# A change to a kernel

A Trainium2 kernel in Tile. Each change is traced through the code before it is run; then its result is given, and at the end why.

## The inputs

From the reference program:

~~~python
D_MODEL = 1024
BATCH = 1
SEQ = 512
DEPTH = 1
D_MIX = D_MODEL
HEAD_SIZE = 64
RWKV_DIM = D_MIX // 2
RWKV_HEADS = RWKV_DIM // HEAD_SIZE
POOL_DIM = D_MIX - RWKV_DIM
POOL_WINDOWS = (2, 4, 8, 16)
POOL_GROUPS = len(POOL_WINDOWS)
POOL_GROUP_DIM = POOL_DIM // POOL_GROUPS
DECAY_LORA = max(32, int(round(1.8 * D_MODEL ** 0.5 / 32)) * 32)
AAA_LORA = max(32, int(round(1.8 * D_MODEL ** 0.5 / 32)) * 32)
GATE_LORA = max(32, int(round(0.6 * D_MODEL ** 0.8 / 32)) * 32)
N_DIR = 2
RWKV_IN = 3 * RWKV_DIM + N_DIR * DECAY_LORA + N_DIR * AAA_LORA + GATE_LORA
D_IN = RWKV_IN + POOL_DIM
RWKV_SPLITS = (RWKV_DIM, 2 * RWKV_DIM, 3 * RWKV_DIM,
               3 * RWKV_DIM + N_DIR * DECAY_LORA,
               3 * RWKV_DIM + N_DIR * DECAY_LORA + N_DIR * AAA_LORA)
GN_EPS = 64e-5
RMS_EPS = 1e-5
N_KEYS = 128
N_EXPERTS = N_KEYS * N_KEYS
PEER_HEADS = 8
PEER_TOPK = 16
PEER_QDIM = 256
PEER_KHALF = PEER_QDIM // 2
PEER_BLOCK = 128
CHUNK = 64
N_PREV_CHUNKS = 8
def setup_inputs(seed=0):
    out = dict(first_inputs(seed))
    for name, value in second_inputs(seed + 1).items():
        if name != "x":
            out[name + "_2"] = value
    return out
def setup_inputs(seed=0):
    import zlib
    import numpy as np
    out = dict(_drawn_inputs(seed))
    spreads = {}
    factors = {'k_k': 3.299,
     'ln_x_w': 3.224,
     'ln_x_b': 3.119,
     'n1_g_2': 5.155,
     'n2_g_2': 5.327,
     'rel_bias_2': 4.732,
     'n3_g_2': 7.283,
     'nf_g_2': 2.781}
    for name, (base, spread) in spreads.items():
        noise = np.random.default_rng([zlib.crc32(name.encode()), seed]).standard_normal(out[name].shape)
        drawn = base * np.exp(spread * noise) if base else spread * noise
        out[name] = __import__('jax').numpy.asarray(drawn.astype(out[name].dtype))
    for name, factor in factors.items():
        out[name] = (out[name] * factor).astype(out[name].dtype)
    return out
~~~

## The kernel

This version passes the check below. Parts that the changes do not touch are left out, as marked.

~~~python
import math
from contextlib import ExitStack
import concourse.bass as bass
import concourse.tile as tile
from concourse import mybir
from concourse._compat import with_exitstack
F32 = mybir.dt.float32
F32R = mybir.dt.float32r
I32 = mybir.dt.int32
U32 = mybir.dt.uint32
AF = mybir.ActivationFunctionType
ALU = mybir.AluOpType
AX = mybir.AxisListType
PSUM = bass.MemoryType.PSUM
T = 512
D = 1024
KD = 8
NH = 8
CH = 64
LAM = math.exp(-0.5)
VEC = [
    ("norm1_w", 8), ("norm2_w", 8), ("norm_f_w", 8), ("n1_g_2", 8), ("n2_g_2", 8), ("n3_g_2", 8),
# ... lines 23 to 25 left out
VOFF = {}
# ... lines 27 to 30 left out
NVEC = _o
C_BO, C_CEN, C_MX, C_ML, C_RSF, C_I2, C_E32, C_M16, C_IND = 0, 128, 256, 384, 448, 960, 1024, 1056, 1088
NCST = 1090
def flip(ap):
    dims = [list(q) for q in ap.ap]
    step, n = dims[-1]
    dims[-1] = [-step, n]
    return bass.AP(tensor=ap.tensor, offset=ap.offset + step * (n - 1), ap=dims)
@with_exitstack
def tile_two_blocks(ctx: ExitStack, tc: tile.TileContext, a: dict, out: bass.AP):
    nc = tc.nc
    V, S, G, PE = nc.vector, nc.scalar, nc.gpsimd, nc.tensor
    def mk(c, name, bufs, space=None, side=None):
        kw = dict(space=space) if space is not None else {}
        return c.enter_context(tc.tile_pool(name=name, bufs=bufs, side=side, reuse_waits="tile", **kw))
    const = mk(ctx, "const", 1)
    ident = const.tile([128, 128], F32, name="ident")
    vec = const.tile([128, NVEC], F32, name="vec")
    nc.sync.dma_start(vec, a["vec"])
    ones = const.tile([128, 128], F32, name="ones")
    table = const.tile([128, 1], F32, name="table")
    V.memset(ones, 1.0)
    def vv(name, j):
        o = VOFF[name] + j
        return vec[:, o:o + 1]
    def split_r(hi, lo, src, eng):
        S.activation(hi, src, AF.Copy)
        eng.tensor_sub(lo, src, hi)
    nb = mk(ctx, "nb", 2)
    def scaled_split(hi, lo, x, g, eng=None):
        S.activation(hi, x, AF.Copy, scale=g)
        (eng or V).scalar_tensor_tensor(lo, x, g, hi, op0=ALU.mult, op1=ALU.subtract)
    def add_squares(acc, pool, tag, x, k, scale=1.0, bufs=None, eng=None):
        if k == 0:
            S.activation(acc, x, AF.Square, scale=scale)
            return
        sq = pool.tile([128, D if bufs else T], F32, tag=tag, name="sq", bufs=bufs)[:, :T]
        S.activation(sq, x, AF.Square, scale=scale)
        (eng or V).tensor_add(acc, acc, sq)
    def total(ps, *accs):
        for t in range(4):
            for n, acc in enumerate(accs):
                PE.matmul(ps[:, t:t + 1], acc[:, t * 128:(t + 1) * 128], ones[:, 0:1], start=n == 0,
                          stop=n == len(accs) - 1)
        return ps
    def inv_rms(ps, eps, mean=1.0 / D):
        ms = nb.tile([128, 4], F32, tag="ms", name="ms")
        V.tensor_scalar(ms, ps[:, :4], mean, eps, op0=ALU.mult, op1=ALU.add)
        S.activation(ms, ms, AF.Sqrt)
        rs = nb.tile([128, 4], F32, tag="rs", name="rs", bufs=3)
        V.reciprocal(rs, ms)
        return rs
    def spread(ps, rs, pool):
        for t in range(4):
            PE.matmul(ps[:, t * 128:(t + 1) * 128], rs[:, t:t + 1].to_broadcast([128, 128]), ident,
                      start=True, stop=True)
        rb = pool.tile([128, T], F32, tag="rb", name="rb")
        S.activation(rb, ps, AF.Copy)
        return rb
    class Lin:
        def __init__(self, pool, w, kd, loeng=None, bufs=3, rbufs=None, part=KD, k0=0):
            self.pool, self.w, self.kd, self.loeng, self.bufs = pool, w, kd, loeng or G, bufs
            self.rbufs, self.part, self.k0 = rbufs or bufs, part, k0
            self.parts = [(k, min(part, kd - k)) for k in range(0, kd, part)]
            self.ready = {}
        def load(self, *fs):
            for p, f in [(p, f) for p in range(len(self.parts)) for f in fs]:
                k0, n = self.parts[p]
                raw = self.pool.tile([128, self.part, 128], F32, tag="wraw", name="wraw", bufs=self.rbufs)
                nc.sync.dma_start(raw[:, :n], self.w[f, :, self.k0 + k0:self.k0 + k0 + n, :])
                hi = self.pool.tile([128, self.part, 128], F32R, tag="whi", name="whi", bufs=self.bufs)
                lo = self.pool.tile([128, self.part, 128], F32R, tag="wlo", name="wlo", bufs=self.bufs)
                split_r(hi[:, :n], lo[:, :n], raw[:, :n], self.loeng)
                self.ready[f, p] = (hi, lo)
        def mm(self, ps, f, xh, xl, m=128):
            if (f, 0) not in self.ready:
                self.load(f)
            n, last = 0, 3 * self.kd - 1
            for p, (k0, nk) in enumerate(self.parts):
                hi, lo = self.ready.pop((f, p))
                for w_, x_ in ((hi, xl), (lo, xh), (hi, xh)):
                    for k in range(nk):
                        PE.matmul(ps, w_[:, k, :m], x_[:, k0 + k, :], start=n == 0, stop=n == last)
                        n += 1
        def mm_rows(self, tiles, xh, xl):
            for _, f in tiles:
                if (f, 0) not in self.ready:
                    self.load(f)
            for p, (k0, nk) in enumerate(self.parts):
                got = [self.ready.pop((f, p)) for _, f in tiles]
                for k in range(nk):
                    for (ps, _), (hi, lo) in zip(tiles, got):
                        for n, (w_, x_) in enumerate(((hi, xl), (lo, xh), (hi, xh))):
                            PE.matmul(ps, w_[:, k, :], x_[:, k0 + k, :], start=k0 + k + n == 0,
                                      stop=k0 + k == self.kd - 1 and n == 2)
    dram = ctx.enter_context(tc.tile_pool(name="dram", bufs=1, space=bass.MemoryType.DRAM))
    xdram = a["xT"].rearrange("(k p) t -> p k t", p=128)
    x1_d = dram.tile([128, KD, T], F32, name="x1_d")
    cx1 = ctx.enter_context(ExitStack())
    with ExitStack() as c1:
        pooled_d = dram.tile([4, 128, T], F32, name="pooled_d")
        gate_d = dram.tile([4, 128, T], F32, name="gate_d")
        ppb = mk(c1, "ppb", 2, PSUM)
        ppf = mk(c1, "ppf", 2, PSUM)
        ppi = mk(c1, "ppi", 1, PSUM)
# ... lines 136 to 138 left out
        def psb(p=ppb):
            return p.tile([128, 512], F32, tag="ps", name="ps")
        cst = lw.tile([128, NCST], F32, name="cst")
        bones = cst[:, C_BO:C_BO + 128]
        ident2 = cst[:, C_I2:C_I2 + 64]
        lora = lw.tile([128, 2, T], F32, name="lora")
        mu = lw.tile([128, 16], F32, name="mu")
        V.tensor_add(mu, vec[:, VOFF["mu0"]:VOFF["mu0"] + 16], vec[:, VOFF["mu1"]:VOFF["mu1"] + 16])
        V.tensor_scalar(mu, mu, -1.0, 1.0, op0=ALU.mult, op1=ALU.add)
        oma = lw.tile([128, 4], F32, name="oma")
        V.tensor_scalar(oma, vec[:, VOFF["k_a"]:VOFF["k_a"] + 4], -1.0, 1.0, op0=ALU.mult, op1=ALU.add)
        nkk_ = lw.tile([128, 4], F32, name="nkk_")
# ... lines 151 to 155 left out
        hi = hp_.tile([128, KD, T], F32R, name="hi")
        lo = hp_.tile([128, KD, T], F32R, name="lo")
        pad = hp_.tile([128, T + 2], F32, name="pad")
# ... lines 159 to 162 left out
        with ExitStack() as c3:
            xp = mk(c3, "xp", 2)
            for k in range(KD):
                xk = xp.tile([128, T], F32, tag="xk", name="xk", bufs=4)
                nc.sync.dma_start(xk, xdram[:, k, :])
                if k == 0:
                    lin.load(*order[:2])
                    acc = xp.tile([128, T], F32, name="acc", bufs=1)
# ... lines 171 to 178 left out
        def shifted(ps, f, dst, m=128):
            V.tensor_mul(pad[:m, 1:T + 1], ps[:m, :], rb1[:m])
            S.activation(dst, pad[:m, 1:T + 1], AF.Copy, scale=mu[:m, f:f + 1])
            V.scalar_tensor_tensor(dst, pad[:m, 0:T], vv("mu0", f)[:m], dst, op0=ALU.mult, op1=ALU.add)
            V.scalar_tensor_tensor(dst, pad[:m, 2:T + 2], vv("mu1", f)[:m], dst, op0=ALU.mult, op1=ALU.add)
        sig = [tw.tile([m, T], F32, name=f"sig{m}") for m in (128, 32)]
        def gate():
            for i in range(4):
                gup = tw.tile([128, 2, 128], F32, tag="gup", name="gup", bufs=2)
                nc.sync.dma_start(gup[:, 0, :], a["g_up"][0:128, i * 128:(i + 1) * 128])
                nc.sync.dma_start(gup[:32, 1, :], a["g_up"][128:160, i * 128:(i + 1) * 128])
                pg = psb(ppw)
                PE.matmul(pg, gup[:, 0, :], sig[0], start=True, stop=False)
                PE.matmul(pg, gup[:32, 1, :], sig[1], start=False, stop=True)
                gt = tw.tile([128, T], F32, tag="sh", name="gt", bufs=2)
                S.activation(gt, pg, AF.Copy)
                nc.sync.dma_start(gate_d[i], gt)
        def pooling(g, ps):
            p = tw.tile([128, T + 32], F32, tag="pool0", name="pool0")
# ... lines 198 to 200 left out
            q = tw.tile([128, T + 32], F32, tag="pool1", name="pool1")
            q2 = tw.tile([128, T + 32], F32, tag="pool2", name="pool2")
# ... lines 203 to 207 left out
            ic = tw.tile([128, T], F32, tag="ic", name="ic")
# ... lines 209 to 212 left out
            pw = tw.tile([128, 128], F32, tag="pw", name="pw")
# ... lines 214 to 216 left out
            pl = tw.tile([128, T], F32, tag="sh", name="pl", bufs=2)
# ... lines 218 to 220 left out
        rkv_d = dram.tile([3, 3, 128, T], F32, name="rkv_d")
        def w_in(n):
# ... lines 223 to 230 left out
            if f < 12:
                n, i = "rkv"[f // 4], f % 4
                if i == 0:
                    t = rkv[n, i] = lw.tile([128, T], F32, tag=n, name=n, bufs=3 if n == "v" else 1)
                    shifted(ps, f, t)
                else:
                    t = tw.tile([128, T], F32, tag="sh", name="sh", bufs=2)
                    shifted(ps, f, t)
                    nc.sync.dma_start(rkv_d[f // 4, i - 1], t)
            elif f == 12:
                t = tw.tile([128, T], F32, tag="sh", name="sh", bufs=2)
# ... lines 242 to 245 left out
            elif f < 16:
                m = 128 if f == 14 else 32
                t = tw.tile([128, T], F32, tag="sh", name="sh", bufs=2)
# ... lines 249 to 255 left out
        tp = mk(c1, "tp2", 1)
        yt = {}
        Q = {}
        slots = [None] * 3
        def open_slots(n, side):
            c = c1.enter_context(ExitStack())
            slots[n] = (mk(c, f"slot{n}", 1, side=side), c)
        def c8(ap):
            return ap.rearrange("p (c t) -> p c t", t=64)
        def mm2(ps, w_, x_, start=True, stop=True):
            for j in (0, 64):
                PE.matmul(ps[j:j + 64], w_[j:j + 64], x_[j:j + 64], start=start, stop=stop, tile_position=(j, j))
        def c4(ps):
            return ps.rearrange("p (c t) -> p c t", t=128)
        mlow = cst[:, C_ML:C_ML + 64]
        mx = cst[:, C_MX:C_MX + 128]
        def head_scale(pp, sq, eps):
# ... lines 273 to 276 left out
            rs = tp.tile([128, 2, 8], F32, tag=f"rs{eps is None}", name="rs", bufs=2)
# ... lines 278 to 291 left out
        def front(i):
            pool = slots[i % 3][0]
            qd = Q[i] = {}
            if i:
                for q, n in enumerate("rkv"):
                    rkv[n, i] = lw.tile([128, T], F32, tag=n, name=n, bufs=3 if n == "v" else 1)
                    nc.sync.dma_start(rkv[n, i], rkv_d[q, i - 1])
            rT, kT, vT = rkv["r", i], rkv["k", i], rkv["v", i]
            wup = lw.tile([128, 4, 128], F32, tag="wup", name="wup", bufs=1)
            nc.sync.dma_start(wup, a["wa_up"][i])
            rbo = tp.tile([128, 128], F32, tag="rbo", name="rbo")
            G.tensor_scalar(rbo, bones, vv("r_k", i), None, op0=ALU.mult)
            sq = tp.tile([128, T], F32, tag="e2", name="sq")
            S.activation(sq, kT, AF.Square, scale=vv("k_k", i))
            nkk = tp.tile([128, T], F32, tag="nkk", name="nkk")
# ... lines 307 to 309 left out
            for d in range(2):
                for n, (tag, b) in enumerate((("sg", "w0"), ("at", "a0"))):
                    pz = psb(ppf)
                    PE.matmul(pz, wup[:, d * 2 + n, :], lora[:, n, :], start=True, stop=True)
                    t = tp.tile([128, T], F32, tag=tag, name=tag, bufs=2)
                    S.activation(t, flip(pz) if d else pz, AF.Sigmoid, bias=vv(b, d * 4 + i))
                    sga.append(t)
            gl = qd["gl"] = pool.tile([128, 2, 8, 128], F32, tag="gl", name="gl")
            rr = []
            for d in range(2):
                u = qd[d] = {}
                sg, at = sga[d * 2:d * 2 + 2]
                def fl(ap):
                    return flip(ap) if d else ap
                cs = tp.tile([128, T], F32, tag="e2", name="cs")
                V.tensor_tensor_scan(cs, cst[:, C_RSF:C_RSF + T], sg, 0.0, op0=ALU.mult, op1=ALU.add)
                en = tp.tile([128, T], F32, tag="e3", name="en")
                S.activation(en, cs, AF.Exp, scale=LAM)
                ex = tp.tile([128, 8, 65], F32, tag="e4", name="e4")
                G.memset(ex[:, :, 0:1], 1.0)
                S.activation(ex[:, :, 1:65], c8(cs), AF.Exp, scale=-LAM)
                za = tp.tile([128, 8, 64], F32, tag="za", name="za", bufs=2)
                V.tensor_mul(za, c8(fl(nkk)), ex[:, :, 0:64])
                rd = u["rd"] = pool.tile([128, 8, 128], F32, tag=f"rd{d}", name="rd")
# ... lines 334 to 336 left out
                kb = tp.tile([128, 8, 128], F32, tag="kb", name="kb")
                bt = tp.tile([128, T], F32, tag="bt", name="bt")
# ... lines 339 to 343 left out
                r_ = tp.tile([128, T], F32, tag="sg", name="r_", bufs=2)
                G.tensor_mul(r_, at, fl(rT))
                rr.append(r_)
                x_ = u["x"] = pool.tile([128, 8, 128], F32, tag=f"x{d}", name="x")
                kc = u["kc"] = pool.tile([128, 8, 128], F32, tag=f"kc{d}", name="kc")
                at_ = u["at"] = pool.tile([128, 8, 64], F32, tag=f"at{d}", name="at")
# ... lines 350 to 371 left out
            bon = qd["bon"] = tp.tile([128, T], F32, tag="bon", name="bon", bufs=3)
            V.tensor_mul(bon, pb, vT)
        def invert(i):
            qd = Q[i]
            lc = qd["gl"][:, :, :, 64:128]
            ld = inv.tile([128, 32, 32], F32, tag="ld", name="ld")
# ... lines 378 to 382 left out
            lr = inv.tile([128, 32, 32], F32, tag="lr", name="lr")
            V.transpose(lr.rearrange("p t s -> p s t"), ld.rearrange("p m s -> p s m"))
            lo16 = inv.tile([128, 16, 32], F32, tag="lo16", name="lo16")
            G.tensor_mul(lo16, ld[:, :16, :], mlo[:, None, :].to_broadcast([128, 16, 32]))
            tr = inv.tile([128, 32, 32], F32, tag="tr", name="tr")
            nc.sync.dma_start(tr.rearrange("p t s -> p (t s)"), a["eye32"])
            def blk(t_, r0, nr, c0, ncol, bc=None):
                dims = [list(q) for q in t_.ap]
                step = [32, 1]
                if bc == "r":
                    step[0] = 0
                if bc == "c":
                    step[1] = 0
                return bass.AP(tensor=t_.tensor, offset=t_.offset + r0 * 32 + c0,
                               ap=[dims[0], [16 * 33, 2], [step[0], nr], [step[1], ncol]])
            for n in range(15):
                nt, ns = 15 - n, n + 1
                tm = inv.tile([128, 128], F32, tag="tm", name="tm")
# ... lines 401 to 403 left out
            dt = inv.tile([128, 32, 32], F32, tag="ld", name="dt")
            V.transpose(dt.rearrange("p m t -> p t m"), tr)
            dn = inv.tile([128, 32, 32], F32, tag="lr", name="dn")
            V.transpose(dn.rearrange("p m s -> p s m"), tr.rearrange("p t s -> p s t"))
            th = qd["th"] = slots[i % 3][0].tile([128, 8, 2, 64], F32, tag="th", name="th")
            G.memset(th, 0.0)
            def m3(ps):
                return ps.rearrange("p (m s) -> p m s", s=32)
            def block(q, c0):
                return th[qsl[q], :, :, c0:c0 + 32].rearrange("p c d s -> p d c s")
# ... lines 414 to 418 left out
            p1 = inv.tile([128, 16, 32], F32, tag="lo16", name="p1")
# ... lines 420 to 427 left out
            tn = inv.tile([128, 2, 16, 32], F32, tag="tr", name="tn")
# ... lines 429 to 450 left out
        def solve(i):
# ... lines 452 to 455 left out
            vf = tp.tile([128, T], F32, tag="vf", name="vf")
# ... lines 457 to 487 left out
        def chain(i):
# ... lines 489 to 491 left out
            def out_(c, d, inter):
                n = 7 - c if d else c
                r_ = qd[d]["rd" if inter else "kc"][:, c, 0:64]
                mm2(po[:, n * 64:n * 64 + 64], th[:, c, d, :] if inter else qd["vt"][:, d, c, :],
                    flip(r_) if d else r_, start=not inter and c == 0 and d == 0, stop=inter and c == 7 and d == 1)
# ... lines 497 to 499 left out
            pzs = ppz.tile([128, 2, 2, 64], F32, tag="pz", name="pzs")
# ... lines 501 to 508 left out
        def back(i):
            qd = Q.pop(i)
            po = qd["po"]
            gt = tp.tile([128, T], F32, tag="gt", name="gt")
            nc.sync.dma_start(gt, gate_d[i])
            o = yt[i] = yb.tile([128, T], F32, tag="y", name="y") if i < 3 else tp.tile([128, T], F32, tag="nkk", name="y")
# ... lines 515 to 518 left out
            sq = tp.tile([128, T], F32, tag="vf", name="sq")
# ... lines 520 to 558 left out
        xt = xp.tile([128, KD, T], F32, name="xt")
# ... lines 560 to 562 left out
        def split2(k, src, xh, xl, eng):
            split_r(xh[:, k, :], xl[:, k, :], src, eng)
        def project(k0, n, xh, xl, done=False):
            lin = Lin(wp, a["w_out"], n, bufs=3, part=4, k0=k0)
            for f in range(KD):
                ps = psb(ppw)
                lin.mm(ps, f, xh, xl)
                V.tensor_add(xt[:, f, :], xt[:, f, :], ps)
                if done:
                    scaled_split(hu[:, f, :], lu[:, f, :], xt[:, f, :], vv("norm2_w", f))
                    add_squares(done, wp, "pd", xt[:, f, :], f)
        def operand():
            return [wp.tile([128, 4, T], F32R, tag=n, name=n) for n in ("ph", "pl")]
        ph, pl = operand()
        for k in range(4):
            t = wp.tile([128, T], F32, tag="pd", name="pd")
# ... lines 579 to 590 left out
        hu = xu.tile([128, KD, T], F32R, name="hu")
        lu = xu.tile([128, KD, T], F32R, name="lu")
        sums = wp.tile([128, T], F32, name="sums")
# ... lines 594 to 597 left out
    st_d = dram.tile([NS - LEAD, 128, ND], F32, name="st_d")
    gates_d = dram.tile([ND // TS, 128, 128, TS], F32, name="gates_d")
    hb = mk(ctx, "hb", 1)
    hi = hb.tile([128, KD, T], F32R, name="hi")
    lo = hb.tile([128, KD, T], F32R, name="lo")
    wb = mk(ctx, "wb", 3)
    def blin(w, kd, loeng=None):
        return Lin(wb, w, kd, loeng, bufs=3, rbufs=3)
    with ExitStack() as c1:
        pk = mk(c1, "pk", 1)
        pss = mk(c1, "pss", 2, PSUM)
        htok = pk.tile([128, D], F32, name="htok")
        acc = pk.tile([128, D], F32, name="acc")
        idx = pk.tile([128, 128], I32, name="idx")
        gw = pk.tile([128, 128], F32, name="gw")
        act = pk.tile([128, 128], F32, name="act")
        coef = pk.tile([128, 128], F32, name="coef")
        fence = pk.tile([128, 1], F32, name="fence")
# ... lines 616 to 621 left out
        def u_load(b):
            raw = wb.tile([128, KD, 128], F32, tag="wraw", name="uraw", bufs=3)
            nc.sync.dma_start(raw, a["peer_ut"][b])
            uh = wb.tile([128, KD, 128], F32R, tag="whi", name="uh")
            ul = wb.tile([128, KD, 128], F32R, tag="wlo", name="ul")
            split_r(uh, ul, raw, V)
            uld[b] = (uh, ul)
        def s_block(b):
# ... lines 630 to 635 left out
            ps = pss.tile([128, ND], F32, tag="pss", name="pss")
# ... lines 637 to 641 left out
            st = pk.tile([128, ND], F32, tag="st" if b < LEAD or b >= NS else "sp", name="st",
# ... lines 643 to 648 left out
        def s_again(b):
            st = held[b] = pk.tile([128, ND], F32, tag="st", name="st", bufs=LEAD + 2)
            nc.sync.dma_start(st, st_d[b - LEAD])
        def gather_dma(s, pool):
            if s >= 256:
                return
            tab, i = (a["peer_u"], s) if s < 128 else (a["peer_v"], s - 128)
            r = rows[s] = pool.tile([128, D], F32, tag="row", name="row", bufs=8 if s >= U1 else 5)
            G.indirect_dma_start(out=r, out_offset=None, in_=tab,
                                 in_offset=bass.IndirectOffsetOnAxis(ap=idx[:, i:i + 1], axis=0))
        def gather(s):
            r = rows.pop(s)
            if s < 128:
                V.scalar_tensor_tensor(r, r, 1.0, htok, op0=ALU.mult, op1=ALU.mult, accum_out=act[:, s:s + 1])
                if s == 127:
                    S.activation(coef, act, AF.Gelu)
                    V.tensor_mul(coef, coef, gw)
            else:
                V.scalar_tensor_tensor(acc, r, coef[:, s - 128:s - 127], acc, op0=ALU.mult, op1=ALU.add)
        with ExitStack() as c2:
# ... lines 669 to 672 left out
            io = hp_.tile([128, 128], F32, name="io")
            G.iota(io, pattern=[[1, 128]], base=0, channel_multiplier=0, allow_small_or_imprecise_dtypes=True)
            vals = hp_.tile([128, 4, 8, 2, 16], F32, name="vals")
            ids = hp_.tile([128, 4, 8, 2, 16], U32, name="ids")
            def top16(v_, i_, s_):
                n = s_.shape[-1]
                V.max(v_[:, 0:8], s_)
                V.max_index(i_[:, 0:8], v_[:, 0:8], s_)
                s2 = tp.tile([128, 128], F32, tag="mr", name="mr")
                V.match_replace(s2[:, :n], v_[:, 0:8], s_, -3.0e38)
                V.max(v_[:, 8:16], s2[:, :n])
                V.max_index(i_[:, 8:16], v_[:, 8:16], s2[:, :n])
            with ExitStack() as c3:
                tp = mk(c3, "tp4q", 2)
                np_ = mk(c3, "np4", 3)
                keys = np_.tile([128, 16, 128], F32, name="keys", bufs=1)
# ... lines 689 to 692 left out
                def normed(k):
                    h = np_.tile([128, T], F32, tag="h", name="h")
                    V.scalar_tensor_tensor(h, xt[:, k, :], vv("norm2_w", k), rb2, op0=ALU.mult, op1=ALU.mult)
                    split_r(hi[:, k, :], lo[:, k, :], h, G)
                    pt = ppt.tile([128, 512], F32, tag="pt", name="pt")
                    PE.transpose(pt[:, :128], h[:, ND:], ident)
                    S.activation(htok[:, k * 128:(k + 1) * 128], pt[:, :128], AF.Copy)
                first_ps = [pps.tile([128, 512], F32, tag="ps", name="ps") for n in range(2)]
                lin.mm_rows([(first_ps[f], f) for f in range(2)], hu, lu)
                for f in range(16):
                    if f < 2:
                        ps = first_ps[f]
                    else:
                        ps = pps.tile([128, 512], F32, tag="ps", name="ps")
# ... lines 707 to 709 left out
                    q = tp.tile([128, T], F32, tag="q", name="q")
                    V.tensor_mul(q, ps, rb2)
                    ps = ppt.tile([128, 512], F32, tag="pt", name="ps")
# ... lines 713 to 715 left out
                    s_ = tp.tile([128, 4, 128], F32, tag="s", name="s", bufs=2)
# ... lines 717 to 723 left out
            def route(t, out):
                v_, i_ = vals[:, t], ids[:, t]
                idf = tp.tile([128, 8, 2, 16], F32, tag="idf", name="idf", bufs=1)
                V.tensor_copy(idf, i_)
                cand = tp.tile([128, 8, 80], F32, tag="cand", name="cand", bufs=1)
                def b4(ap, n):
                    return ap[:, :, :, None].to_broadcast([128, 8, ap.shape[2], n])
# ... lines 731 to 735 left out
                top = tp.tile([128, 8, 16], F32, tag="top", name="top", bufs=1)
                pos = tp.tile([128, 8, 16], U32, tag="pos", name="pos", bufs=1)
# ... lines 738 to 740 left out
                ab = tp.tile([128, 2, 8, 16], U32, tag="ab", name="ab", bufs=1)
                V.tensor_scalar(ab[:, 0], pos, 3, None, op0=ALU.logical_shift_right)
                V.tensor_scalar(ab[:, 1], pos, 7, None, op0=ALU.bitwise_and)
                abf = tp.tile([128, 2, 8, 16], F32, tag="abf", name="abf", bufs=1)
                V.tensor_copy(abf, ab)
                ij = tp.tile([128, 2, 8, 16], F32, tag="ij", name="ij", bufs=1)
                late = tp.tile([128, 8, 16], F32, tag="late", name="late", bufs=1)
# ... lines 748 to 754 left out
                gt = tp.tile([128, 8, 16], F32, tag="gt", name="gt", bufs=1)
# ... lines 756 to 758 left out
                e12 = tp.tile([128, 2, 8, 16], F32, tag="e12", name="e12", bufs=1)
                for p in range(2):
                    for hh in range(2):
                        hs_ = slice(hh * 4, hh * 4 + 4)
                        oh = tp.tile([128, 4, 16, 16], F32, tag="oh", name="oh", bufs=2)
# ... lines 764 to 768 left out
                sm = tp.tile([128, 2, 8], F32, tag="sm", name="sm", bufs=1)
# ... lines 770 to 778 left out
                pt = ppt.tile([128, 512], F32, tag="pt", name="pt")
                for n, src in enumerate((e12[:, 0], e12[:, 1], gt)):
                    PE.transpose(pt[:, n * 128:(n + 1) * 128], src.rearrange("p h s -> p (h s)"), ident)
                tr = out[t] = tp.tile([128, 3, 128], F32, tag="gtr", name="gtr", bufs=2)
                S.activation(tr.rearrange("p a t -> p (a t)"), pt[:, :384], AF.Copy)
            done_ = [0, 0]
            def fill(n):
                for _ in range(n):
                    if done_[0] < NS - HOLD:
                        s_block(seq[done_[0]])
                        done_[0] += 1
            def row_u():
                n = done_[1]
                if n < U1:
                    if n + 4 < U1:
                        gather_dma(n + 4, rp)
                    gather(n)
                    done_[1] += 1
            def gates(t, tr, other):
                for hf in range(128 // TS):
                    stg = tp.tile([128, 128, TS], F32, tag="stg", name="stg", bufs=2)
                    for q in range(TS // 8):
                        t0 = hf * TS + q * 8
                        oo = [tp.tile([128, 8, 128], F32, tag=f"o{n}", name=f"o{n}") for n in range(2)]
# ... lines 803 to 807 left out
                        for e in (0, 4):
                            pg = ppg.tile([128, 4, 128], F32, tag="pg", name="pg")
# ... lines 810 to 840 left out
        xt = xbig.tile([128, KD, T], F32, name="xt")
        with ExitStack() as c2:
# ... lines 843 to 845 left out
            pv = [psv.tile([128, 512], F32, name=f"pv{n}") for n in range(6)]
            vld, gld, sp = {}, {}, {}
            def v_dma(b, gates=True):
                raw = vp_.tile([128, D], F32, tag="vraw", name="vraw", bufs=3)
                nc.sync.dma_start(raw, a["peer_v"][b * 128:(b + 1) * 128, :])
                vld[b] = raw
                if b % 4 == 0 and gates:
                    v_gate(b)
            def v_gate(b):
                gt = vp_.tile([128, ND // TS, 4, TS], F32, tag="gate", name="gate")
                nc.sync.dma_start(gt, gates_d[:, :, b:b + 4, :].rearrange("g p b t -> p g b t"))
                for i in range(4):
                    gld[b + i] = gt[:, :, i, :]
            def v_hi(b):
                vh = vp_.tile([128, D], F32R, tag="vh", name="vh")
                S.activation(vh, vld[b], AF.Copy)
                vld[b] = (vld[b], vh)
            def v_lo(b):
                raw, vh = vld[b]
                vl = vp_.tile([128, D], F32R, tag="vl", name="vl")
                V.tensor_sub(vl, raw, vh)
                vld[b] = (vh, vl)
            def g_mul(b):
                st = held[b]
                V.tensor_mul(st.rearrange("p (g t) -> p g t", t=TS), st.rearrange("p (g t) -> p g t", t=TS), gld.pop(b))
            def g_split(b):
                st = held.pop(b)
                gh = gp.tile([128, ND], F32R, tag="gh", name="gh")
                gl = gp.tile([128, ND], F32R, tag="gl", name="gl")
                split_r(gh, gl, st, V)
                sp[b] = (gh, gl)
# ... lines 877 to 879 left out
            def gs(b):
                return U1 + (256 - U1) * sum(cost[:b]) // sum(cost)
# ... lines 882 to 899 left out
            for b in range(128):
# ... lines 901 to 920 left out
                for t in range(NT_):
                    ts_ = slice(t * 128, (t + 1) * 128)
                    for q, (l_, r_) in enumerate(((gl, vh), (gh, vl), (gh, vh))):
                        for e in range(2):
                            PE.matmul(pv[t * 2 + e], l_[:, ts_], r_[:, e * 512:(e + 1) * 512],
                                      start=b == 0 and q == 0, stop=b == 127 and q == 2)
            by_hand.close()
            tok = [gp.tile([128, D], F32, tag="row", name="tok", bufs=8) for _ in range(NT_)]
# ... lines 929 to 931 left out
            gc = gp.tile([128, KD], F32, name="gc", bufs=1)
            of, og = VOFF["norm_f_w"], VOFF["n1_g_2"]
            V.tensor_mul(gc, vec[:, of:of + KD], vec[:, og:og + KD])
            acc1 = gp.tile([128, D], F32, tag="row", name="acc1", bufs=8)[:, :T]
            acc2 = gp.tile([128, D], F32, tag="row", name="acc2", bufs=8)[:, :T]
            for k in range(KD):
                pt = pss.tile([128, 512], F32, tag="pss", name="pt")
# ... lines 939 to 945 left out
            r1 = inv_rms(total(pss.tile([128, 512], F32, tag="pss", name="pn"), acc1), 1e-5)
            r2 = gp.tile([128, 4], F32, name="r2", bufs=1)
            V.tensor_mul(r2, r1, r1)
            V.tensor_mul(r2, r2, total(pss.tile([128, 512], F32, tag="pss", name="pn"), acc2)[:, :4])
            r2 = inv_rms(r2, 1e-6)
            V.tensor_mul(r2, r2, r1)
            rbf = spread(pss.tile([128, 512], F32, tag="pss", name="pn"), r1, nx)
            rb = spread(pss.tile([128, 512], F32, tag="pss", name="pn"), r2, nx)
    def normed_f():
        for k in range(KD):
            V.scalar_tensor_tensor(xt[:, k, :], xt[:, k, :], vv("norm_f_w", k), rbf, op0=ALU.mult, op1=ALU.mult)
    def follow(ppn, sqp, gname):
        acc = sqp.tile([128, T], F32, tag="acc", name="acc", bufs=1)
        def feed(k):
# ... lines 960 to 962 left out
            if k == KD - 1:
                last = sqp.tile([128, T], F32, tag="sq", name="last")
# ... lines 965 to 969 left out
            if not gname:
                S.activation(xt[:, k, :], xt[:, k, :], AF.Copy, scale=vv("nf_g_2", k))
            if last is not None:
                ps = total(ppn.tile([128, 512], F32, tag="ps", name="ps"), acc, last)
                feed.rs = inv_rms(ps, 1e-6)
                feed.ps = ppn.tile([128, 512], F32, tag="ps", name="ps")
                feed.rb = spread(feed.ps, feed.rs, nx)
        return feed
    def ffn(wi, wo, rb, gname, first=None, last=False):
        with ExitStack() as c2:
            hp_ = mk(c2, "hpf", 1)
            tp = mk(c2, "tpf", 2)
            ppn = mk(c2, "ppnf", 2, PSUM)
            pps = mk(c2, "ppsf", 6, PSUM)
            dh = hp_.tile([128, 22, T], F32R, name="dh")
            dl = hp_.tile([128, 22, T], F32R, name="dl")
            lin = blin(wi, KD)
            lout = blin(wo, 22)
            order = [n * 22 + f for f in range(22) for n in range(2)]
            for n in range(3):
                lin.load(order[n])
            first_ps = [pps.tile([128, 512], F32, tag="ps", name="ps") for n in range(3)]
            lin.mm_rows(list(zip(first_ps, order)), hi, lo)
            def product(n):
                if n < 3:
                    ps = first_ps[n]
                else:
                    ps = pps.tile([128, 512], F32, tag="ps", name="ps")
                    lin.mm(ps, order[n], hi, lo)
                if n + 3 < 44:
                    lin.load(order[n + 3])
                return ps
            for f in range(22):
                pg = product(2 * f)
                pu = product(2 * f + 1)
                sg = tp.tile([128, T], F32, tag="sg", name="sg")
                V.tensor_mul(sg, pg, rb)
                S.activation(sg, sg, AF.Silu)
                up = tp.tile([128, T], F32, tag="up", name="up")
# ... lines 1009 to 1014 left out
            for f in range(KD):
                ps = pps.tile([128, 512], F32, tag="ps", name="ps")
                lout.mm(ps, f, dh, dl)
                V.scalar_tensor_tensor(xt[:, f, :], ps, 0.5, xt[:, f, :], op0=ALU.mult, op1=ALU.add)
                feed(f)
            if last:
# ... lines 1021 to 1029 left out
    with ExitStack() as c1:
        hp_ = mk(c1, "hpm", 1)
        ppl = mk(c1, "ppl", 2, PSUM, side="right")
        lin = blin(a["w_in_2"], KD)
        la, lb = blin(a["w_a"], 4), blin(a["w_b"], 4)
        oh_ = hp_.tile([128, 8, T], F32R, name="oh_")
        ol_ = hp_.tile([128, 8, T], F32R, name="ol_")
        qka = hp_.tile([128, 4, 2, T], F32, name="qka")
        qki = hp_.tile([128, 5, T], F32, name="qki")
        va = hp_.tile([128, 4, T], F32, name="va")
        ga = [qka[:, f // 2, f % 2, :] for f in range(KD)]
        gb = [qki[:, f, :] for f in range(5)] + [va[:, f, :] for f in range(3)]
        def mm(lin_, f, xh, xl, pool=ppl, m=128):
            ps = pool.tile([128, 512], F32, tag="ps", name="ps")
            lin_.mm(ps[:m], f, xh, xl, m)
            return ps
        with ExitStack() as c2:
            qp = mk(c2, "qp", 1)
            qb = qp.tile([128, 4, T], F32, name="qb")
            kb = qp.tile([128, T], F32, name="kb")
            vb = qp.tile([128, 4, 128], F32, name="vb")
            wi = qp.tile([128, 4, 8], F32, name="wi")
            tp = mk(c2, "tpa", 2)
            pps = mk(c2, "ppsa", 2, PSUM)
            ppt = mk(c2, "ppta", 2, PSUM)
            ppo = mk(c2, "ppoa", 1, PSUM)
            ppi = mk(c2, "ppia", 1, PSUM)
            lin.load(0)
            rope = qp.tile([128, 2, T], F32, name="rope")
            nc.sync.dma_start(rope, a["rope"])
            rperm = qp.tile([128, 128], F32, name="rperm")
            nc.sync.dma_start(rperm, a["rperm"])
            sel = qp.tile([128, 3, T], F32, name="sel")
            quad = qp.tile([128, 128], F32, name="quad")
            V.memset(quad, 0.0)
            V.memset(quad[0:64, 64:128], -1.0e30)
            def rows(f, dst, m=128):
                ps = mm(lin, f, hi, lo, m=m)
                if f + 1 < 39:
                    lin.load(f + 1)
                V.tensor_mul(dst, ps[:m], n2.rb[:m])
            def rotate(src, dst, m=128):
                pr = ppt.tile([128, 512], F32, tag="pt", name="pr")
                PE.matmul(pr[:m], rperm[:m, :m], src, start=True, stop=True)
                t1 = tp.tile([128, T], F32, tag="r", name="t1", bufs=3)
                G.tensor_mul(t1[:m], src, rope[:m, 0, :])
                t2 = tp.tile([128, T], F32, tag="r", name="t2", bufs=3)
                V.tensor_mul(t2[:m], pr[:m], rope[:m, 1, :])
                V.tensor_add(dst, t1[:m], t2[:m])
            def roped(f, dst):
                rows(f, dst)
                rotate(dst, dst)
            def tokens(f, dst):
                fm = tp.tile([128, T], F32, tag="r", name="fm", bufs=3)
                rows(f, fm)
                pt = ppt.tile([128, 512], F32, tag="pt", name="pt")
                for t in range(4):
                    PE.transpose(pt[:, t * 128:(t + 1) * 128], fm[:, t * 128:(t + 1) * 128], ident)
                S.activation(dst, pt.rearrange("p (t m) -> p t m", m=128), AF.Copy)
            def select(qt):
                n = (qt + 1) * 128
                ts_ = slice(qt * 128, (qt + 1) * 128)
                sc = tp.tile([128, T], F32, tag="isc", name="isc", bufs=1)
                for h in range(8):
                    js = slice((h % 2) * 64, (h % 2) * 64 + 64)
                    ps = ppi.tile([128, 512], F32, tag="ps", name="ps")
                    PE.matmul(ps[:, :n], qki[js, h // 2, ts_], qki[js, 4, :n], start=True, stop=True)
                    r = tp.tile([128, T], F32, tag="r", name="r", bufs=3)
                    S.activation(r[:, :n], ps[:, :n], AF.Relu, scale=0.125)
                    if h == 0:
                        V.tensor_scalar(sc[:, :n], r[:, :n], wi[:, qt, 0:1], None, op0=ALU.mult)
                    else:
                        V.scalar_tensor_tensor(sc[:, :n], r[:, :n], wi[:, qt, h:h + 1], sc[:, :n],
                                               op0=ALU.mult, op1=ALU.add)
                V.memset(sc[0:64, n - 64:n], -1.0e30)
                for _ in range(16):
                    m8 = tp.tile([128, 8], F32, tag="m8", name="m8")
                    V.max(m8, sc[:, :n])
                    V.match_replace(sc[:, :n], m8, sc[:, :n], -3.0e38)
                V.tensor_scalar(sel[:, qt - 1, :n], sc[:, :n], -2.0e38, -1.0e30, op0=ALU.is_gt, op1=ALU.mult)
            def attend(br, i, qt, bias=None):
                n = (qt + 1) * 128
                ts_ = slice(qt * 128, (qt + 1) * 128)
                js = [slice(j * 64, j * 64 + 64) for j in range(2)]
                po = ppo.tile([128, 128], F32, tag="po", name="po")
                ps = [pps.tile([128, 512], F32, tag="ps", name="ps") for j in range(2)]
                for c in range(0, n, 256):
                    cs = slice(c, min(c + 256, n))
                    for j in range(2):
                        q_, k_ = (qka[js[j], i, 0, ts_], qka[js[j], i, 1, cs]) if br == 0 else \
                            (qb[js[j], i, ts_], kb[js[j], cs])
                        PE.matmul(ps[j][:, cs], q_, k_, start=True, stop=True)
                sm = tp.tile([128, 4, 2], F32, tag="sm", name="sm", bufs=4)
                p = [tp.tile([128, T], F32, tag="p", name="p", bufs=3) for j in range(2)]
                for j in range(2):
                    bs = bias[:, j, T - n:T] if br == 0 else sel[:, qt - 1, :n] if qt else quad
                    V.scalar_tensor_tensor(p[j][:, :n], ps[j][:, :n], 0.125, bs, op0=ALU.mult, op1=ALU.add)
                    V.tensor_reduce(sm[:, 0, j:j + 1], p[j][:, :n], axis=AX.X, op=ALU.max)
                V.tensor_scalar(sm[:, 1], sm[:, 0], -1.0, None, op0=ALU.mult)
                for j in range(2):
                    S.activation(p[j][:, :n], p[j][:, :n], AF.Exp, bias=sm[:, 1, j:j + 1], accum_out=sm[:, 2, j:j + 1])
                V.reciprocal(sm[:, 3], sm[:, 2])
                pn = []
                for j in range(2):
                    V.tensor_scalar(p[j][:, :n], p[j][:, :n], sm[:, 3, j:j + 1], None, op0=ALU.mult)
                    pt = ppt.tile([128, 512], F32, tag="pt", name="pt")
                    for kt in range(qt + 1):
                        ks = slice(kt * 128, (kt + 1) * 128)
                        PE.transpose(pt[:, ks], p[j][:, ks], ident)
                    t = tp.tile([128, T], F32, tag="pn", name="pn", bufs=3)
                    S.activation(t[:, :n], pt[:, :n], AF.Copy)
                    pn.append(t)
                for kt in range(qt + 1):
                    for j in range(2):
                        v_, v0 = (va, (2 * i + j) * 64) if br == 0 else (vb, j * 64)
                        PE.matmul(po[js[j], :], v_[:, kt, v0:v0 + 64], pn[j][:, kt * 128:(kt + 1) * 128],
                                  start=kt == 0, stop=kt == qt)
                split_r(oh_[:, br * 4 + i, ts_], ol_[:, br * 4 + i, ts_], po, V)
            for f in range(4):
                roped(f, qki[:, f, :])
            fm = tp.tile([128, T], F32, tag="r", name="fm", bufs=3)
            rows(4, fm)
            rotate(fm[:64], qki[:64, 4, :], 64)
            nc.sync.dma_start(qki[64:, 4, :], qki[:64, 4, :])
            pt = ppt.tile([128, 512], F32, tag="pt", name="pt")
            for t in range(4):
                PE.transpose(pt[:, t * 128:(t + 1) * 128], fm[:, t * 128:(t + 1) * 128], ident)
            S.activation(wi, pt.rearrange("p (t m) -> p t m", m=128)[:, :, 64:72], AF.Copy, scale=8 ** -0.5)
            for i in range(4):
                bias = tp.tile([128, 2, T], F32, tag="bias", name="bias")
# ... lines 1160 to 1162 left out
                tokens(7 + 3 * i, va[:, :, i * 128:(i + 1) * 128])
                for qt in range(4):
                    attend(0, i, qt, bias)
                if i < 3:
                    select(i + 1)
            roped(17, kb)
            tokens(18, vb)
            def others():
                for f in range(8):
                    rows(23 + f, ga[f])
                    yield
                S.activation(qka[:, 0:2], qka[:, 0:2], AF.Sigmoid)
                S.activation(qka[:, 2:4], qka[:, 2:4], AF.Sigmoid)
                for f in range(8):
                    rows(31 + f, gb[f])
                    yield
                    V.tensor_mul(ga[f], ga[f], mm(la, f, oh_[:, 0:4, :], ol_[:, 0:4, :]))
            beside = others()
            for i in range(4):
                roped(19 + i, qb[:, i, :])
                for qt in range(4):
                    attend(1, i, qt)
                    next(beside, None)
            for _ in beside:
                pass
        with ExitStack() as c2:
            mp = mk(c2, "mp", 1)
            tp = mk(c2, "tpg", 2)
            ppn = mk(c2, "ppnm", 2, PSUM)
            pps = mk(c2, "ppsg", 4, PSUM)
            mh = mp.tile([128, KD, T], F32R, name="mh")
            ml = mp.tile([128, KD, T], F32R, name="ml")
            S.activation(qki, qki, AF.Sigmoid)
            S.activation(va[:, 0:3], va[:, 0:3], AF.Sigmoid)
            lo2 = blin(a["w_out_2"], KD, V)
            for f in range(KD):
                pb = mm(lb, f, oh_[:, 4:8, :], ol_[:, 4:8, :], pps)
                sg = tp.tile([128, T], F32, tag="sg", name="sg")
                V.tensor_mul(sg, gb[f], pb)
# ... lines 1202 to 1204 left out
            first_ps = [pps.tile([128, 512], F32, tag="ps", name="ps") for f in range(2)]
            lo2.mm_rows(list(zip(first_ps, range(2))), mh, ml)
            for f in range(KD):
                ps = first_ps[f] if f < 2 else mm(lo2, f, mh, ml, pps)
                V.tensor_add(xt[:, f, :], xt[:, f, :], ps)
                n3(f)
    ffn(a["ffn2_w_in"], a["ffn2_w_out"], n3.rb, None, last=True)
def _layout(inputs):
    import numpy as np
# ... lines 1214 to 1216 left out
    def cols(v):
        v = np.asarray(v).reshape(-1)
        n = -(-v.size // 128)
        p = np.zeros(n * 128, v.dtype)
        p[:v.size] = v
        return p.reshape(n, 128).T
    def lin(w):
        d, n = w.shape
        return c(w.reshape(d // 128, 128, n // 128, 128).transpose(2, 1, 0, 3))
# ... lines 1226 to 1260 left out
    o["wq"] = lin(f["peer_wq"][0])
    o["keys"] = c(f["peer_keys"][0].reshape(16, 128, 128).transpose(2, 0, 1))
    o["peer_u"] = c(f["peer_u"][0])
    o["peer_ut"] = c(f["peer_u"][0].reshape(128, 128, 8, 128).transpose(0, 3, 2, 1))
# ... lines 1265 to 1268 left out
    w = f["w_in_2"][0]
    qa, ka, va, qb, kb, vb, qi, ki, wi, ga, gb = np.split(w, np.cumsum(
        [512, 512, 512, 512, 128, 128, 512, 64, 8, 1024])[:10], axis=1)
    pair = [4 * j + i for i in range(4) for j in range(2)]
    qbp = qb.reshape(D, 8, 64)[:, pair].reshape(D, 512)
    cut = [slice(i * 128, i * 128 + 128) for i in range(4)]
    o["w_in_2"] = lin(np.concatenate(
        [qi, ki, wi, np.zeros((D, 56), w.dtype)] + [m[:, c_] for c_ in cut for m in (qa, ka, va)]
        + [kb, vb, qbp, ga, gb], axis=1))
    o["w_a"] = lin(f["w_branch_a_2"][0])
# ... lines 1279 to 1299 left out
def kernel(**inputs):
# ... lines 1301 to 1307 left out
    aps = {n: nc.dram_tensor(n, v.shape, _mybir.dt.from_np(v.dtype), kind="ExternalInput").ap()
           for n, v in arrays.items()}
    out = nc.dram_tensor("out", (D, T), F32, kind="ExternalOutput").ap()
# ... lines 1311 to 1315 left out
~~~

## The check

Each version is built for the chip and then run in the instruction-level simulator with its race detector on. The run must end, and the outputs must be finite and agree with the reference within bounds. A version can fail by a data race, a semaphore race, a deadlock, NaN or inf, wrong values, a read of memory that it has not written, or a refusal by the build. The simulator fills memory that was never written with NaN and refuses most reads of bytes that still belong to an earlier tile. Tile gives a tile its slot at its first write; tiles of one tag take their slots in the order in which the code first writes them, while other ready work may be reordered; a deadlock over slots is found when the kernel is built.

## Change 1, to the kernel above

~~~diff
--- before.py
+++ after.py
@@ -1052,8 +1052,7 @@
             tp = mk(c2, "tpa", 2)
             pps = mk(c2, "ppsa", 2, PSUM)
             ppt = mk(c2, "ppta", 2, PSUM)
-            ppo = mk(c2, "ppoa", 1, PSUM)
-            ppi = mk(c2, "ppia", 1, PSUM)
+            ppo = mk(c2, "ppoa", 2, PSUM)
             lin.load(0)
             rope = qp.tile([128, 2, T], F32, name="rope")
             nc.sync.dma_start(rope, a["rope"])
@@ -1090,22 +1089,28 @@
                 n = (qt + 1) * 128
                 ts_ = slice(qt * 128, (qt + 1) * 128)
                 sc = tp.tile([128, T], F32, tag="isc", name="isc", bufs=1)
-                for h in range(8):
-                    js = slice((h % 2) * 64, (h % 2) * 64 + 64)
-                    ps = ppi.tile([128, 512], F32, tag="ps", name="ps")
-                    PE.matmul(ps[:, :n], qki[js, h // 2, ts_], qki[js, 4, :n], start=True, stop=True)
-                    r = tp.tile([128, T], F32, tag="r", name="r", bufs=3)
-                    S.activation(r[:, :n], ps[:, :n], AF.Relu, scale=0.125)
-                    if h == 0:
-                        V.tensor_scalar(sc[:, :n], r[:, :n], wi[:, qt, 0:1], None, op0=ALU.mult)
-                    else:
-                        V.scalar_tensor_tensor(sc[:, :n], r[:, :n], wi[:, qt, h:h + 1], sc[:, :n],
-                                               op0=ALU.mult, op1=ALU.add)
+                for i in range(4):
+                    ps = [pps.tile([128, 512], F32, tag="ps", name="ps") for j in range(2)]
+                    for j in range(2):
+                        js = slice(j * 64, j * 64 + 64)
+                        PE.matmul(ps[j][:, :n], qki[js, i, ts_], qki[js, 4, :n], start=True, stop=True)
+                    for j in range(2):
+                        h = 2 * i + j
+                        r = tp.tile([128, T], F32, tag="r", name="r", bufs=3)
+                        S.activation(r[:, :n], ps[j][:, :n], AF.Relu, scale=0.125)
+                        if h == 0:
+                            V.tensor_scalar(sc[:, :n], r[:, :n], wi[:, qt, 0:1], None, op0=ALU.mult)
+                        else:
+                            V.scalar_tensor_tensor(sc[:, :n], r[:, :n], wi[:, qt, h:h + 1], sc[:, :n],
+                                                   op0=ALU.mult, op1=ALU.add)
+                    yield
                 V.memset(sc[0:64, n - 64:n], -1.0e30)
-                for _ in range(16):
+                for k in range(16):
                     m8 = tp.tile([128, 8], F32, tag="m8", name="m8")
                     V.max(m8, sc[:, :n])
                     V.match_replace(sc[:, :n], m8, sc[:, :n], -3.0e38)
+                    if k % 2:
+                        yield
                 V.tensor_scalar(sel[:, qt - 1, :n], sc[:, :n], -2.0e38, -1.0e30, op0=ALU.is_gt, op1=ALU.mult)
             def attend(br, i, qt, bias=None):
                 n = (qt + 1) * 128
@@ -1155,6 +1160,7 @@
             for t in range(4):
                 PE.transpose(pt[:, t * 128:(t + 1) * 128], fm[:, t * 128:(t + 1) * 128], ident)
             S.activation(wi, pt.rearrange("p (t m) -> p t m", m=128)[:, :, 64:72], AF.Copy, scale=8 ** -0.5)
+            keys = (None for qt in (1, 2) for _ in select(qt))
             for i in range(4):
                 bias = tp.tile([128, 2, T], F32, tag="bias", name="bias")
                 nc.sync.dma_start(bias, a["bias"][:, 2 * i:2 * i + 2, :])
@@ -1163,8 +1169,9 @@
                 tokens(7 + 3 * i, va[:, :, i * 128:(i + 1) * 128])
                 for qt in range(4):
                     attend(0, i, qt, bias)
-                if i < 3:
-                    select(i + 1)
+                    if i:
+                        for _ in range(2):
+                            next(keys, None)
             roped(17, kb)
             tokens(18, vb)
             def others():
@@ -1180,9 +1187,17 @@
             beside = others()
             for i in range(4):
                 roped(19 + i, qb[:, i, :])
-                for qt in range(4):
+            for _ in keys:
+                pass
+            keys = select(3)
+            for qt in range(4):
+                if qt == 3:
+                    for _ in keys:
+                        pass
+                for i in range(4):
                     attend(1, i, qt)
                     next(beside, None)
+                    next(keys, None)
             for _ in beside:
                 pass
         with ExitStack() as c2:
~~~

### Trace

1. Hunks in the diff's order.
 - Pools: `ppoa` goes from 1 to 2 bufs, and `ppia` (1 buf) is gone.
 - `select` becomes a generator. Its scores are made two heads at a time in `pps` tag "ps". It yields after each head pair and after every second top-8 round.
 - `keys` chains select(1) and select(2) after `wi` is written.
 - The branch 0 loop advances `keys` twice per attend for i of 1 to 3, in place of the `select(i + 1)` call.
 - Branch 1: all four `roped(19 + i, ...)` come first, then `keys` is drained, then `keys = select(3)`. The loops are swapped to qt outer and i inner, with a drain at qt == 3 and one `next` on each of `beside` and `keys` per attend.

2. PSUM space. Before, the banks were ppl 2, pps 2, ppt 2, ppo 1, ppi 1, which is 8. After, they are ppl 2, pps 2, ppt 2, ppo 2, which is 8. A [128,128] F32 `po` is padded to one bank. The total matches the eight banks the Trainium skill gives per partition, so it fits. No SBUF tile is added.

3. Is `ppi` still named in this scope? The only printed use here was in the old `select`, and it now takes `pps`. The other `ppi` belongs to the first block and is made by its own `mk`. Closed.

4. Head indexing. For i=0, j=0: h=0, rows 0:64, `qki[js, 0]`. For i=0, j=1: h=1, rows 64:128, `qki[js, 0]`. For i=3, j=1: h=7, `qki[js, 3]`. The old form gave h//2 and (h%2)*64, so the pairs are the same. The accumulation into `sc` still runs h=0..7, and h==0 initialises it through `V.tensor_scalar`. Values are unchanged.

5. Two matmuls with K=64 sit on different row groups, back to back. Can they write one bank together? The Trainium skill warns that different row tiles may not write one bank at the same time. Here `ps[0]` and `ps[1]` are two live tiles, each a full 2 KiB bank, so the banks differ. A later pair reuses a bank only after the Relu that reads the earlier tile, and that Relu waits on the matmul. At n=512 one output is 2048 bytes, exactly one bank. Closed.

6. Slots of `pps` and deadlock. `attend` takes two "ps" tiles and reads both in its `scalar_tensor_tensor` calls before returning. `select` takes two and reads both with `S.activation` before `yield`. No "ps" tile stays needed across a yield, so the next pair always waits on work already written above it. The "r" tiles (bufs 3) and `m8` (bufs 2) are also consumed before each yield. `po` with two slots only relaxes a wait.

7. `sc` has bufs=1 and lives across yields. Can two selects hold it at once? The chained expression starts select(2) only after select(1) has returned, past its final write of `sel`. select(3) is created after `for _ in keys: pass`. A generator also runs nothing until its first `next`. One `sc` is open at a time, and no other printed tile uses tag "isc".

8. Count the steps. One select has 4 head-pair yields and 8 more from k odd in 0..15, so 12, with the write of `sel` after the twelfth. Branch 0 gives 3 × 4 × 2 = 24 nexts. Next 13 finishes select(1), writing `sel[:, 0, :256]`, and starts select(2). Next 24 reaches select(2)'s twelfth yield, leaving its final `V.tensor_scalar` undone. Is `sel[:, 1]` then missing? The drain after the four `roped` calls runs it, before `attend(1, i, 1)` and `attend(1, i, 2)`. Closed by that drain.

9. select(3): qt 0, 1 and 2 give 4 nexts each, 12 in all, so its `sel` write is again pending. At qt == 3 the inner drain precedes the attends and writes `sel[:, 2, :512]`. Later `next(keys, None)` calls return None. qt=0 uses `quad`, filled by memsets.

10. Aliasing is the sharp place: `gb[0..4]` are `qki[:, f, :]`, and `others()` overwrites `gb[0..3]` while select(3) is still open. `beside` call 1 writes `ga[0]` and call 8 writes `ga[7]`, both in `qka`. Call 9, at qt=2, i=0, applies the sigmoids and writes `gb[0]`, which is `qki[:, 0, :]`. select(3) reads `qki` only in its first four steps, all at qt=0, i=0..3. Steps 5 to 12 touch `sc` and `m8` only. So every read of `qki` stands earlier in the code, and Tile's tracking orders the overwrite behind it.

11. Do `ga` writes hit live `qka`? Its readers are the branch 0 attends, all issued before. `gb[5..7]` lie in `va`, also read only in branch 0. Branch 1 reads `qb`, `kb` and `vb`, which are separate tiles. The four `qb` slices are all written before the first `attend(1, ...)`.

12. Weight order. `rows(f)` loads f+1: 19, 20, 21, 22 lead to a load of 23, then `others` uses 23 to 38 in turn, so each piece is ready once and popped once. In the second half the order is w31 used, w32 loaded, la f loaded and used, w32 used, w33 loaded. At most two pieces wait unused against three slots. Nothing is left unpopped, since 38 + 1 < 39 is false.

13. Branch 1's loop swap writes `oh_[:, 4 + i, ts_]` once for each of 16 pairs, the same set. `mm(la, ...)` reads `oh_[:, 0:4, :]`, complete since branch 0. `lb` reads 4:8 in the next scope, after everything.

14. Names. `keys` rebinds an earlier tile name whose scope has ended. The expression's `qt` and `select`'s `i`, `k` are local. `tp` and `pps` resolve to `tpa` and `ppsa` for every step, because both generators end inside the `with`. First reads of `wi` and `qki` follow their writes, the DMA into `qki[64:, 4, :]` included. The bias-loading lines are partly left out, but no changed line depends on them.

15. Weighing: no fault was found. The riskiest new access is select(3)'s read of `qki` beside the `gb` writes. It is closed by four reading steps at qt=0 against the first `rows(31 + f, gb[f])` at call 9. The pending last writes of select(2) and select(3) are closed by the two drains. The forecast is a pass.

Verdict before the run: it passes the check (chance of passing: 93 in 100).

### Result

The version passed the check. It also gave the right result on a Trainium2 chip.

## Why change 1 passed

A near version read memory that it had not written, or went out of bounds:

~~~text
RuntimeError: Attempt to read data for sbuf tensor sel_20104 (id: 2845) accessed memory that's potentially conflicting with
  - dl_17763 (line 985, id: 2571)
~~~

From that version to this one:

~~~diff
--- before.py
+++ after.py
@@ -1188,4 +1188,6 @@
             for i in range(4):
                 roped(19 + i, qb[:, i, :])
+            for _ in keys:
+                pass
             keys = select(3)
             for qt in range(4):
~~~

The easiest place to break is the last statement of each `select`. It now stands after the twelfth `yield`: four head pairs plus eight odd values of `k`. Branch 0 gives 3 × 4 × 2 = 24 `next(keys, None)` calls. Call 13 finishes select(1), and call 24 stops at select(2)'s twelfth `yield`. The `V.tensor_scalar(sel[:, qt - 1, :n], ...)` that writes `sel[:, 1, :384]` is then still pending.

`for _ in keys: pass`, before `keys = select(3)`, runs it. The near version differs only in lacking those two lines. Rebinding `keys` drops the suspended generator, so that write is never issued. `attend(1, i, 2)` still reads `sel[:, 1, :384]`. The message names a read of `sel` in bytes that still belong to `dl`, the earlier `ffn` tile. It does not name the slice, so `sel[:, 1]` is the likely one, by the count.

The deciding rule comes from the code: a generator's tail runs only on the resume after its last `yield`. That unwritten bytes are refused is the simulator's rule, shown by the message. In the kernel before the change, `select(i + 1)` was a plain call that ran to its end. select(3) has the same pending tail after 12 nexts, and the drain under `if qt == 3` closes it. What the near version would give on a chip was not run.

The trace in hindsight. The forecast was right. Step 8 decided it: 12 yields per select, 24 nexts, select(2)'s final write left undone, closed by the drain. The near version's failure bears out that count. Step 9 applied the same count to select(3). The pass with the right result on the chip settles the doubts over paired `pps` banks (step 5), slots (step 6) and `qki` reuse by `gb` (step 10) for this version. Step 14 touched left-out bias lines without resting the verdict on them. The trace named no fault.

To carry over. When a function becomes a generator advanced by counted `next` calls, count its yields against the calls and find the line that resumes it past the last `yield` before its name is rebound or its result is read.
